# A change to a kernel

A Trainium2 kernel in raw Bass. Each change is traced through the code before it is run; then its result is given, and at the end why.

## The inputs

From the reference program:

~~~python
D_MODEL = 1024
BATCH = 1
SEQ = 256
DEPTH = 2
DEC_BATCH = 8
DEC_SEQ = 1
PAST_LEN = 256
PAGE_SIZE = 128
D_POOL = D_MODEL // 2
POOL_WINDOWS = (2, 4, 8, 16)
POOL_GROUP = D_POOL // len(POOL_WINDOWS)
POOL_HIST = max(POOL_WINDOWS) - 1
D_CONV = D_MODEL // 2
CONV_WIDTH = 3
HEAD_DIM = 64
N_HEADS = D_MODEL // HEAD_DIM
N_KV = 4
GROUP = N_HEADS // N_KV
D_ATTN = N_HEADS * HEAD_DIM
D_KV = N_KV * HEAD_DIM
ROT_DIM = HEAD_DIM // 4
ROPE_THETA = 500000.0
CMP_LEN = 32
CMP_STRIDE = 16
SEL_LEN = 64
N_SEL = 8
WINDOW = 512
Q_BLOCK = 64
FORCE_SCORE = 1.0e4
LN_EPS = 1e-5
ALPHA = (2 * DEPTH) ** 0.25
BETA = (8 * DEPTH) ** -0.25
IN_SIZES = (D_POOL, D_POOL,
            D_CONV, D_CONV, D_CONV, D_CONV,
            D_ATTN, D_KV, D_KV, D_KV, D_KV, D_KV, D_KV, 3 * N_HEADS, D_ATTN,
            3 * D_MODEL)
D_IN = sum(IN_SIZES)
kernel_name = 'nsa_pool_conv_gated_hybrid_step'
~~~

The reference program's inputs, by name, type and shape:

~~~text
x_prompt: float32 [1, 256, 1024]
x_sample: float32 [8, 1, 1024]
cache_k_cmp: float32 [2, 20, 128, 4, 64]
cache_v_cmp: float32 [2, 20, 128, 4, 64]
cache_k_sel: float32 [2, 20, 128, 4, 64]
cache_v_sel: float32 [2, 20, 128, 4, 64]
page_table: int32 [8, 2]
state_k_win: float32 [2, 8, 256, 4, 64]
state_v_win: float32 [2, 8, 256, 4, 64]
state_pool: float32 [2, 8, 15, 512]
state_conv: float32 [2, 8, 2, 512]
w_in: float32 [2, 1024, 9776]
pool_w: float32 [2, 4, 128, 128]
pool_scale: float32 [2, 512]
conv_w: float32 [2, 3, 512]
cmp_pe: float32 [2, 2, 32, 64]
cmp_w: float32 [2, 2, 2048, 64]
proj_a: float32 [2, 512, 1024]
proj_b: float32 [2, 512, 1024]
proj_c: float32 [2, 1024, 1024]
w_out: float32 [2, 1024, 1024]
ln_g: float32 [2, 1024]
ln_b: float32 [2, 1024]
~~~

## The kernel

This version passes the check below. Parts that the changes do not touch are left out, as marked.

~~~python
from contextlib import ExitStack
import numpy as np
import concourse.bass as bass
from concourse import mybir
F32 = mybir.dt.float32
F32R = mybir.dt.float32r
BF16 = mybir.dt.bfloat16
I32 = mybir.dt.int32
ALU = mybir.AluOpType
ACT = mybir.ActivationFunctionType
AX_X = mybir.AxisListType.X
P = 128
DEPTH = 2
D_MODEL = 1024
SEQ = 256
NB = 8
T = SEQ + NB
PAST = 256
KEYS = PAST + 1
HD = 64
HEADS = 16
PAIRS = HEADS // 2
GP = 2
R = 4
CT = 16
TAPS = 32
CMP_CACHED = NB * 2 * 4 * P // 2
CMP_OWN = 2 * 4 * SEQ // 2
NC = 15
KT8 = D_MODEL // P
ALPHA = (2 * DEPTH) ** 0.25
EPS = 1e-5
QK = HD ** -0.5
MASKED = -1.0e30
FLOOR = -1.0e29
WINDOWS = (2, 4, 8, 16)
HIST = 15
KC, VC, KS, KW, VS, VW, Q, NG = 0, 2, 4, 6, 8, 10, 12, 20
PU, CB, CC, CX, PZ, CZ, AZ = 21, 25, 29, 33, 37, 41, 45
KEPT = 53
LATE = 38
Y_A_HI, Y_B_HI, Y_C_HI, M_HI = VS, CZ, KC, AZ
LATE_PV = 46
ROPED = [KS, KS + 1, KW, KW + 1] + list(range(Q, Q + 8))
ROPE_PAIRS = [KS, KW] + list(range(Q, Q + 8, 2))
RING = 5
K_HI, Q_HI = 2, 6
WARM = 11
PRM = {}
# ... lines 50 to 54 left out
N_PRM = _at
CST = {}
# ... lines 57 to 61 left out
    CST[_name] = (_at, _n)
    _at += _n
N_CST = _at
ST_PP, ST_PS, ST_CP, ST_CS, N_ST = 0, 60, 540, 548, 612
FIRST_TILES = [*range(KC, VS), *range(Q, NG + 1), *range(VS, Q), *range(NG + 1, 25)]
COMPRESS_STEPS = (
    {16: [("cmp_k", 0)], 18: [("cmp_sum", 0), ("cmp_v", 0)], 19: [("cmp_rope", 0)], 21: [("cmp_sum", 1)]},
    {10: [("cmp_k", 0)], 12: [("cmp_v", 0)], 13: [("cmp_sum", 0)], 16: [("cmp_rope", 0)], 18: [("cmp_sum", 1)]})
AFTER_PLACE = {
    8: [("cmp_swap", 0)], 9: [("rope", 0)], 10: [("cmp_swap", 1)], 11: [("rope", 1)], 13: [("rope", 2)],
# ... lines 72 to 74 left out
AFTER_OUT = {1: [("shift", 0)], 3: [("square", 0), ("square", 1)], 4: [("square", 2), ("square", 3)],
             5: [("square", 4)], 6: [("square", 5)]}
def make_order(l):
    order = []
    for n, tile in enumerate(FIRST_TILES):
        order += [("dense", tile)] + AFTER_PLACE.get(n, [])
# ... lines 81 to 84 left out
    for p in range(PAIRS):
# ... lines 86 to 88 left out
        for g2 in range(2):
# ... lines 90 to 100 left out
                order.append(("q_split", p + 1))
            if u in CMP_PV_AFTER:
                order.append(("cmp_pv", CMP_PV_AFTER.index(u)))
            if g2 and p > 0:
                order.append(("pv", p - 1))
            if g2:
                order.append(("scale", u))
            if g2 and p > 0:
                order.append(("pv_out", p - 1))
            if u in POOL_AFTER:
                order.append(("pool", POOL_AFTER.index(u)))
    order += [("turn", HEADS - 2), ("one_cmp_scores", 0), ("one_scores", 0), ("dense", 41), ("turn", HEADS - 1),
              ("dense", 42), ("pv", PAIRS - 1), ("pv_out", PAIRS - 1), ("one_turn", 0), ("conv", 0), ("dense", 43), ("one_pv", 0), ("conv", 1),
              ("dense", 44), ("conv", 2), ("dense", 45), ("one_scores", 1), ("dense", 46), ("one_turn", 1),
              ("one_cmp_turn", 0), ("conv", 3), ("dense", 47), ("one_pv", 1), ("silu", 0), ("mix", 0),
              ("dense", 48), ("one_out", 0), ("silu", 1), ("mix", 1), ("dense", 49), ("conv", 4), ("mix", 2),
# ... lines 117 to 133 left out
POOL_AFTER = (2, 3, 4, 6, 7, 9, 10, 12)
CMP_PV_AFTER = (3, 5)
GATE_RING = 3
COPIES = 4
Y_PARTS = [(CB, Y_B_HI, 4), (PU, Y_A_HI, 4)] + [(Q + 2 * n, Y_C_HI + 2 * n, 2) for n in range(4)]
ORDERS = [make_order(l) for l in range(DEPTH)]
STEPS = [(l, step, i) for l in range(DEPTH) for step, i in ORDERS[l]]
_silu = [s for s in ORDERS[0] if s[0] == "silu" or s[0] == "dense" and s[1] >= AZ]
SIGMOIDS, SIGMOIDS_BEFORE = len(_silu), {s: n + 1 for n, s in enumerate(_silu)}
SLOTS_OF_STEP = {"dense": 1, "cmp_k": 1, "cmp_v": 1, "gate": 1, "merge": 2, "out": 1, "pre_k": 1, "pre_v": 1}
COMPRESS = ("cmp_k", "cmp_v", "pre_k", "pre_v")
SLOT_OF, SLOTS, SPLIT_SLOTS = {}, 0, []
# ... lines 146 to 151 left out
SPLIT_NO = {n: d for d, n in enumerate(SPLIT_SLOTS)}
SPLITS = len(SPLIT_SLOTS)
HI_RING = 3
D0, D1, SA, SB, PT0, PT1, OT, MI = range(8)
def banks_of(l, step, i):
    if step in ("pre_k", "pre_v"):
        return [] if i else [(PT0, PT1)[step == "pre_v"]]
    if l and step in ("cmp_k", "cmp_v"):
# ... lines 160 to 168 left out
    if step in ("turn", "cmp_pv"):
# ... lines 170 to 188 left out
def plan_fills():
    fill, total = {}, [0] * 8
    for l, step, i in STEPS:
        for j, b in enumerate(banks_of(l, step, i)):
            total[b] += 1
            fill[l, step, i, j] = (b, total[b])
    return fill
FILL = plan_fills()
BY_SLOT = set(SLOTS_OF_STEP)
def filled_count(l, step, i, j):
    bank, k = FILL[l, step, i, j]
    return bank, sum(1 for (_, s, _, _), (b, m) in FILL.items() if b == bank and m <= k and s not in BY_SLOT)
def plan_splits():
    split = {}
    for l, step, i in STEPS:
        if (l, step, i) in SLOT_OF and step not in COMPRESS:
# ... lines 205 to 216 left out
SPLIT_AT = plan_splits()
SWAP_AFTER = {SLOT_OF[l, "dense", n + 1] + 1: (l, n) for l in range(DEPTH) for n in [KC, VC] + ROPE_PAIRS}
PARAMS_AT = {SLOT_OF[l, "dense", RING]: l for l in range(DEPTH)}
CROSS_AFTER = {SLOT_OF[l, step, 0] + l: (l, n) for l in range(DEPTH) for n, step in enumerate(("cmp_k", "cmp_v"))}
ROPE_Z = [0, 2, 0, 2, 4, 6]
VECTOR_STEPS = 100
def trunk(nc, x_in, weights, params, consts, pages, kcmp, vcmp, ksel, vsel, kwin, vwin,
          y_out, kv_out, state_out, kwin_out, vwin_out):
    n_pool = kcmp.shape[1]
    with ExitStack() as ctx:
        def sb(name, shape, dt=F32):
            return ctx.enter_context(nc.sbuf_tensor(name, shape, dt))
        def sem(name):
            return ctx.enter_context(nc.semaphore(name))
        bank = [ctx.enter_context(nc.psum_tensor(f"bank{b}", [P, 512], F32)) for b in range(8)]
        def shared(name, shape, at, dt=F32R):
            return nc.alloc_sbuf_tensor_at(name, shape, dt, offset=at)
# ... lines 234 to 248 left out
        cache_a = sb("cache_a", [P, 10 * GP * PAST])
        cache_b = sb("cache_b", [P, 10 * GP * PAST])
        prm = sb("prm", [P, N_PRM])
        cst = sb("cst", [P, N_CST])
        page = sb("page", [1, NB * 2], I32)
        mask_pick = sb("mask_pick", [P, 2, P], BF16)
        mask_rows = sb("mask_rows", [P, HD], BF16)
        ones = sb("ones", [P, P])
        less_ones = sb("less_ones", [P, P])
        eps = sb("eps", [P, 1])
        v_rows = sb("v_rows", [P, 2, 4 * P])
# ... lines 260 to 273 left out
        probs_t = sb("probs_t", [P, 2, 2, 384])
# ... lines 275 to 291 left out
        NE = HIST + SEQ
# ... lines 293 to 307 left out
        cmp_o = [[flat[:, at + j * GP * SEQ:at + (j + 1) * GP * SEQ].rearrange("p (g t) -> p g t", g=GP)
                  for j in range(2)] for flat, at in ((hk, 0), (mf, KT8 * T - 2 * GP * SEQ))]
# ... lines 310 to 314 left out
        own_rows = [c[:, CMP_CACHED:CMP_CACHED + CMP_OWN].rearrange("p (s u m) -> p s u m", s=KT8, u=2)
                    for c in (cache_a, cache_b)]
        p_one = probs_flat[:, 0:2 * KEYS].rearrange("p (a n) -> p a n", a=2)
        p_one_t = probs_t[:, :, :, :].rearrange("p a b n -> p (a b n)")[:, 0:4 * P].rearrange("p (a n) -> p a n", a=2)
        o_one = probs_flat[:, 768:768 + 2 * GP * P]
        cmp_view = [c[:, 0:CMP_CACHED].rearrange("p (s t) -> p s t", t=4 * HD) for c in (cache_a, cache_b)]
        k_one = cache_a[:, 0:NB * GP * KEYS].rearrange("p (b g t) -> p b g t", b=NB, g=GP)
        v_one = cache_b[:, 0:NB * 2 * 2 * P].rearrange("p (b t n) -> p b t n", b=NB, t=2)
        def c(name):
            at, n = CST[name]
            return cst[:, at:at + n]
        def pr(name, i=0, n=None):
            at, size = PRM[name]
            return prm[:, at + i:at + i + (size if n is None else n)]
        ident, perm = c("ident"), c("perm")
        consts_loaded, pages_loaded = sem("consts_loaded"), sem("pages_loaded")
        x_loaded = [sem(f"x_pair{k}_loaded") for k in range(KT8 // 2)]
        params_loaded = sem("params_loaded")
        landed = [sem(f"weight_landed{s}") for s in range(RING)]
        cmp_k_landed, cmp_v_landed = sem("cmp_k_landed"), sem("cmp_v_landed")
# ... lines 335 to 337 left out
        x_ready = sem("x_ready")
# ... lines 339 to 345 left out
        tables_ready = sem("tables_ready")
        ones_ready = sem("ones_ready")
        vector_step = sem("vector_step")
        roped = sem("roped")
        z_clear = sem("z_clear")
        rope_landed = [sem(f"rope_halves{u}_landed") for u in range(len(ROPE_PAIRS))]
        own_landed = [sem("own_k_halves_landed"), sem("own_v_halves_landed")]
        cmp_in_ready, cmp_swapped = sem("cmp_in_ready"), sem("cmp_swapped")
# ... lines 354 to 383 left out
        def wait_slot(eng, l, step, i, j=None):
            s = SLOT_OF[l, step, i] + (SLOTS_OF_STEP[step] - 1 if j is None else j)
            eng.wait_ge(slots_done, RING + s + 1)
        def wait_filled(eng, l, step, i, j=0):
            b, k = filled_count(l, step, i, j)
            eng.wait_ge(filled[b], k)
        def wait_emptied(eng, l, step, i, j=0):
            b, k = FILL[l, step, i, j]
            eng.wait_ge(emptied[b], k)
        @block.sync
        def _(sp):
            def load(row, i):
                return sp.dma_start(ring[:, i % RING, :, :], weights[row].rearrange("a p (k n) -> (a p) k n", k=KT8)
                                    ).then_inc(landed[i % RING], 16)
# ... lines 398 to 420 left out
            def cross(l, which):
                for j in range(1 if l else 2):
                    wait_emptied(sp, l, ("cmp_k", "cmp_v")[which], 0, j)
                if l:
                    wait_emptied(sp, l - 1, ("pre_k", "pre_v")[which], 0)
                for at in (0, HD):
                    sp.dma_start(other[HD - at:2 * HD - at, which], halves[at:at + HD, which]
                                 ).then_inc(other_landed[which], 16)
# ... lines 429 to 433 left out
            for n in range(2, SLOTS):
# ... lines 435 to 442 left out
                if n in PARAMS_AT:
                    l = PARAMS_AT[n]
                    sp.wait_ge(x_ready, (l + 1) * (KT8 // 2))
                    sp.dma_start(prm[:, :], params[l]).then_inc(params_loaded, 16)
            for k in range(KT8 // 2):
# ... lines 448 to 455 left out
        def _(pool):
            pool.dma_start(page[:, :], pages).then_inc(pages_loaded, 16)
            pool.memset(ones[:, :], 1.0 / D_MODEL).then_inc(ones_ready, 1)
            pool.memset(eps[:, :], EPS)
            pool.memset(zf, 0.0).then_inc(z_clear, 1)
            for which in range(2):
                pool.memset(own_rows[which][:, :, 1, :], 0.0)
            for t in (kc_all, vc_all, kc_bd):
                dims = " ".join("abcd"[:len(t.shape) - 1])
                pool.memset(t[tuple(slice(None) for _ in t.shape)].rearrange(f"p {dims} -> p ({dims})"), 0.0)
            pool.memset(p_cmp[:, :], 0.0)
            pool.memset(less_ones[:, :], -1.0 / D_MODEL)
            pool.wait_ge(landed[RING - 1], 16)
            pool.dma_start(cst[:, :], consts).then_inc(consts_loaded, 16)
            pool.wait_ge(consts_loaded, 16)
            pool.tensor_copy(mask_pick[:, :, :], c("mask_pick").rearrange("p (a n) -> p a n", a=2))
            pool.tensor_copy(mask_rows[:, :], c("mask_rows")).then_inc(tables_ready, 1)
            pool.wait_ge(pages_loaded, 16)
            def load_pages(l, cache, dst_of, landed_sem):
                with pool.Fori(0, NB) as b:
                    for half in range(2):
                        pg = pool.value_load(page[0:1, bass.ds(b * 2 + half, 1)], min_val=0, max_val=n_pool - 1)
                        pool.dma_start(dst_of(b, half), cache[bass.ds(l, 1), bass.ds(pg, 1)].rearrange(
                            "a b p n -> (a b p) n" if len(cache.shape) == 4 else "a b p g n -> (a b p) g n")
                            ).then_inc(landed_sem, 16)
            def cmp_dst(view):
                return lambda b, half: view[:, bass.ds(b * 2 + half, 1), :].rearrange("p s t -> p (s t)")
            def go():
                pool.sem_inc(pool_goes, 1)
            for l in range(DEPTH):
                if l == 0:
                    pool.wait_ge(x_ready, KT8 // 2)
                    go()
                    load_pages(l, kcmp, cmp_dst(cmp_view[0]), cmp_k_landed)
                    load_pages(l, vcmp, cmp_dst(cmp_view[1]), cmp_v_landed)
                pool.wait_ge(roped, l * len(ROPED) + 4)
                go()
                pool.dma_start(kv_out[bass.ds(l, 1), :, 0:VS].rearrange("a p n t -> (a p) n t"), h[:, 0:VS, :]
                               ).then_inc(k_stored, 16)
                pool.wait_ge(max_ready, l * HEADS + 2)
                wait_slot(pool, l, "cmp_k", 0)
                go()
                load_pages(l, ksel, lambda b, half: k_one[:, bass.ds(b, 1), :, half * P:half * P + P].rearrange(
# ... lines 499 to 502 left out
                pool.dma_start(kv_out[bass.ds(l, 1), :, VS:Q].rearrange("a p n t -> (a p) n t"), h[:, VS:Q, :]
                               ).then_inc(v_stored, 16)
                wait_slot(pool, l, "cmp_v", 0)
                go()
                load_pages(l, vsel, lambda b, half: v_one[:, bass.ds(b, 1), half, :].rearrange(
# ... lines 508 to 552 left out
                               vwin[bass.ds(l, 1)].rearrange("a p n -> (a p) n")).then_inc(win_v_landed, 16)
                if l + 1 < DEPTH:
                    wait_filled(pool, l, "one_scores", 1)
                    wait_emptied(pool, l, "merge", 0)
                    go()
                    load_pages(l + 1, kcmp, cmp_dst(cmp_view[0]), cmp_k_landed)
                    wait_filled(pool, l, "one_pv", 1)
                    go()
                    load_pages(l + 1, vcmp, cmp_dst(cmp_view[1]), cmp_v_landed)
                for i in range(1, KT8 - 1):
# ... lines 563 to 566 left out
                    go()
                    pool.tensor_tensor(z_sum, z_sum if i > 1 else z[:, 0, :], z[:, i, :], ALU.add).then_inc(z_summed, 1)
                    pool.wait_ge(squared, l * KT8 + i + 1)
                    go()
                    pool.tensor_tensor(h[:, 0, :], h[:, 0, :], h[:, i, :], ALU.add).then_inc(squares_summed, 1)
                    pool.wait_ge(z_summed, l * (KT8 - 2) + i)
                    pool.wait_ge(squares_summed, l * (KT8 - 2) + i)
            wait_emptied(pool, DEPTH - 1, "out", KT8 - 1)
            go()
            pool.tensor_tensor(z_all, z_sum, z[:, KT8 - 1, :], ALU.add).then_inc(all_summed, 1)
            pool.wait_ge(win_copied, 2 * COPIES * DEPTH * 16)
            pool.wait_ge(k_stored, DEPTH * 16)
# ... lines 579 to 581 left out
        def _(pe):
            pe.sem_inc(slots_done, RING)
            def keep_warm(times, columns):
                for n in range(times):
                    pe.matmul(bank[OT][:, 0:columns], ones[:, :], c("rope_c")[:, 0:columns] if columns > P else ones[:, :],
                              start=True, stop=True)
            pe.wait_ge(ones_ready, 1)
            keep_warm(WARM, P)
            for l in range(DEPTH):
                def weight(i):
                    s = i % RING
                    pe.wait_ge(landed[s], (i // RING + 1) * 16)
                    return ring[:, s]
                def split_weight_at(i):
                    d = SPLIT_NO[i]
                    pe.wait_ge(w_lo_ready, d + 1)
                    return w_hi[:, d % HI_RING], w_lo[:, i % RING]
                def out_bank(step, i, j=0):
                    b, k = FILL[l, step, i, j]
                    if k > 1:
                        pe.wait_ge(emptied[b], k - 1)
                    return bank[b]
                def done(ins, step, i, j=0):
                    b, _ = FILL[l, step, i, j]
                    ins.then_inc(filled[b], 1)
                def product(out, w, rhs, k0=0, kn=KT8, ready=None):
                    w_high, w_rest = w
                    for k in range(kn):
                        if ready:
                            ready(k)
                        high, rest = rhs(k)
                        pe.matmul(out, w_high[:, k0 + k, :], high, start=(k == 0), stop=False)
                        pe.matmul(out, w_rest[:, k0 + k, :], high, start=False, stop=False)
                        ins = pe.matmul(out, w_high[:, k0 + k, :], rest, start=False, stop=(k == kn - 1))
                    return ins
                def own_scores(out, n, keys):
                    for q in range(2):
                        for gp in range(GP):
                            for b4 in range(4):
                                b = 4 * q + b4
                                ins = pe.matmul(out[32 * b4:32 * b4 + 32, 0:n], q_pad[:, b, gp, :], keys(b, gp),
                                                start=(q == 0 and gp == 0), stop=(q == 1 and gp == 1),
                                                skip_group_check=True)
                    return ins
                def cached_tap(out, w, which, tap):
                    return pe.matmul(out[:, 0:CMP_CACHED // KT8].rearrange("p (n m) -> p n m", m=32), w[:, tap, :],
                                     tap_view[which][:, tap], start=(tap == 0), stop=(tap == KT8 - 1))
                def x_tile(k):
                    return x_hi[:, k, :], x_lo[:, k, :]
# ... lines 631 to 655 left out
                for step, i in ORDERS[l]:
                    if step == "dense":
# ... lines 658 to 660 left out
                        elif i == 0:
# ... lines 662 to 674 left out
                            for n in range(2):
                                for k in range(KT8):
                                    if n == 0 and k % 2 == 0:
                                        pe.wait_ge(x_ready, l * (KT8 // 2) + k // 2 + 1)
                                    ins = pe.matmul(outs[n], ws[n][0][:, k, :], x_lo[:, k, :], start=False,
                                                    stop=(k == KT8 - 1))
                                ins.then_inc(slots_done, 1)
                    elif step == "v_rows":
                        if l == 0 and i == 0:
                            pe.wait_ge(tables_ready, 1)
                        if i == 0:
                            for n in (VW, VW + 1):
# ... lines 687 to 696 left out
                                               v_new_c[:, gp, :, :].rearrange("p a b -> p (a b)"), ident)
                        done(ins, step, i)
                    elif step == "gates":
                        wait_emptied(pe, l, "dense", NG)
                        out = out_bank(step, i)
                        for qi in range(2):
                            pe.transpose(out[:, qi * P:qi * P + P], h[:, NG, (1 - qi) * P:(2 - qi) * P], ident)
# ... lines 704 to 707 left out
                    elif step in ("pre_k", "pre_v"):
                        which = int(step == "pre_v")
                        if i == 0:
                            pre_bank = out_bank(step, 0)
                            pe.wait_ge(cmp_v_landed if which else cmp_k_landed, (l + 2) * 16 * 2 * NB)
                            pre_w = weight(SLOT_OF[l, step, 0])
                        ins = cached_tap(pre_bank, pre_w, which, i)
                        if i == KT8 - 1:
                            ins.then_inc(slots_done, 1)
                    elif step in ("cmp_k", "cmp_v"):
                        which = int(step == "cmp_v")
                        outs = [out_bank(step, i, j) for j in range(1 if l else 2)]
                        if l == 0:
                            pe.wait_ge(cmp_v_landed if which else cmp_k_landed, 16 * 2 * NB)
                        pe.wait_ge(cmp_in_ready, 2 * l + 1 + which)
                        pe.wait_ge(cmp_swapped, 2 * l + 1 + which)
                        w = weight(SLOT_OF[l, step, i])
                        own = own_rows[which]
# ... lines 726 to 778 left out
                        def factors(rows, part):
                            q_high, k_high = z_r[rows, Q_HI + i % 2, :], z_r[rows, K_HI:K_HI + 4, :]
                            q_rest, k_rest = h_r[rows, tile, :], h_r[rows, KS:KS + 4, :]
                            return ((q_high, k_high), (q_rest, k_high), (q_high, k_rest))[part]
                        def late_scores(g2, br, part):
                            q_of, k_of = factors(slice(g2 * HD, g2 * HD + HD), part)
                            return pe.matmul(late[g2][:, br * 2 * P:(br + 1) * 2 * P], q_of[:, P:2 * P],
                                             k_of[:, 2 * br + gp, 0:2 * P], start=(br == 0 and part == 0), stop=False,
                                             skip_group_check=True)
                        def early_scores(g2, part):
                            q_of, k_of = factors(slice(g2 * HD, g2 * HD + HD), part)
                            return pe.matmul(early[:, g2 * 2 * P:(g2 + 1) * 2 * P].rearrange("p (a n) -> p a n", a=2),
                                             q_of[:, 0:P], k_of[:, gp:gp + 3:2, 0:P],
                                             start=(g2 == 1 and part == 0), stop=False, skip_group_check=True)
                        def masked(blocks, g2, half):
                            rows = slice(g2 * HD, g2 * HD + HD)
                            return pe.matmul(blocks[:, :, half * HD:half * HD + HD], mask_pick[rows, half, :],
                                             mask_rows[rows, :].unsqueeze(1).to_broadcast([HD, blocks.shape[1], HD]),
                                             start=False, stop=(half == 1), skip_group_check=True)
# ... lines 798 to 841 left out
                                if gp == GP - 1:
                                    done(ins, step, i, j)
                    elif step == "pv":
                        gp, r = i // R, i % R
                        if i == 0:
                            wait_emptied(pe, l, "v_rows", 0)
                            wait_emptied(pe, l, "v_rows", 1)
                        out = out_bank(step, i)
                        for br in range(2):
                            for g2 in range(2):
                                wait_emptied(pe, l, "turn", 2 * i + g2, br)
                            for half, (q0, k0) in enumerate(((0, 0), (P, SEQ))):
                                for g2 in range(2):
                                    col = br * 256 + (2 * gp + g2) * HD
                                    ins = pe.matmul(out[g2 * HD:g2 * HD + HD, q0:SEQ], v_rows[:, half, col:col + HD],
                                                    probs_t[:, g2, br, k0:k0 + SEQ - q0],
                                                    start=(br == 0 and half == 0), stop=(br == 1 and half == 1), skip_group_check=True)
                        done(ins, step, i)
                    elif step == "one_cmp_scores":
                        out = out_bank(step, i)
# ... lines 862 to 943 left out
                        def merge_tile(k):
                            return h_r[:, M_HI + k, :], m_lo[:, k, :]
# ... lines 946 to 991 left out
        def _(act):
            def round_weight(slot, d):
                act.activation(w_hi[:, d % HI_RING], ring[:, slot % RING], ACT.Copy).then_inc(w_hi_ready, 1)
# ... lines 995 to 1003 left out
            for l in range(DEPTH):
                def emptied_by(ins, step, i, j=0):
                    ins.then_inc(emptied[FILL[l, step, i, j][0]], 1)
                def cached_out(layer, step, which):
                    b = FILL[layer, step, 0, 0][0]
                    src = bank[b][:, :].rearrange("p (b t g n) -> p t b g n", b=NB, t=2, g=4)
                    for t in range(2):
                        ins = act.activation(halves[:, which, 0:NB, :, 8 * t:8 * t + 8], src[:, t], ACT.Copy)
                    ins.then_inc(emptied[b], 1)
                def round_next(step, i, which=None):
                    for n, d in enumerate(SPLIT_AT.get((l, step, i), [])):
                        if which is not None and n != which:
                            continue
                        slot = SPLIT_SLOTS[d]
                        act.wait_ge(landed[slot % RING], (slot // RING + 1) * 16)
                        if d >= HI_RING:
                            act.wait_ge(slots_done, RING + SPLIT_SLOTS[d - HI_RING] + 1)
                        round_weight(slot, d)
                for step, i in ORDERS[l]:
                    if step != "norm":
                        round_next(step, i)
                    if step == "dense":
                        wait_slot(act, l, step, i)
                        if i == LATE:
                            act.wait_ge(pooled, 4 * (l + 1))
                        if i == LATE_PV:
                            wait_filled(act, l, "pv", PAIRS - 1)
                        src = bank[FILL[l, step, i, 0][0]][:, 0:T]
                        if i >= AZ:
                            act.activation(h[:, i, :], src, ACT.Sigmoid).then_inc(sigmoids, 1)
# ... lines 1034 to 1084 left out
                    elif step == "exp":
                        p, g2 = divmod(i, 2)
                        act.wait_ge(max_ready, l * HEADS + i + 1)
                        if p:
                            wait_filled(act, l, "turn", i - 2, 1)
                        late = bank[(SA, SB)[g2]][:, :]
                        early = bank[MI][:, g2 * 2 * P:(g2 + 1) * 2 * P]
# ... lines 1092 to 1101 left out
                                emptied_by(ins, "scores", p, 2)
                    elif step == "turn":
                        wait_filled(act, l, step, i, 0)
                        if i >= 2:
                            wait_filled(act, l, "pv", i // 2 - 1)
                        emptied_by(act.activation(probs_t[:, i % 2, 0, :], bank[PT0][:, 0:384], ACT.Copy), step, i, 0)
                        wait_filled(act, l, step, i, 1)
                        emptied_by(act.activation(probs_t[:, i % 2, 1, :], bank[PT1][:, 0:384], ACT.Copy), step, i, 1)
                    elif step == "cmp_pv":
                        act.wait_ge(k_stored, (l + 1) * 16)
                        for j in range(2):
# ... lines 1113 to 1181 left out
        def _(dve):
            def rest_of_weight(slot, d):
                dve.tensor_tensor(w_lo[:, slot % RING], ring[:, slot % RING], w_hi[:, d % HI_RING].bitcast(F32),
                                  ALU.subtract).then_inc(w_lo_ready, 1)
            def rest_of_input(k):
                dve.tensor_tensor(x_lo[:, 2 * k:2 * k + 2, :], m[:, 2 * k:2 * k + 2, :],
                                  x_hi[:, 2 * k:2 * k + 2, :].bitcast(F32), ALU.subtract).then_inc(x_ready, 1)
# ... lines 1189 to 1195 left out
            for l in range(DEPTH):
                steps = [0]
                def link(ins):
                    steps[0] += 1
                    ins.then_inc(vector_step, 1)
                    dve.wait_ge(vector_step, l * VECTOR_STEPS + steps[0])
                def emptied_by(ins, step, i, j=0):
                    ins.then_inc(emptied[FILL[l, step, i, j][0]], 1)
                    wait_emptied(dve, l, step, i, j)
                def rest_next(step, i, which=None):
                    for n, d in enumerate(SPLIT_AT.get((l, step, i), [])):
                        if which is not None and n != which:
                            continue
                        dve.wait_ge(w_hi_ready, d)
                        rest_of_weight(SPLIT_SLOTS[d], d)
                for step, i in ORDERS[l]:
# ... lines 1212 to 1215 left out
                        emptied_by(dve.tensor_tensor(h[:, i, :], h[:, i, :], bank[FILL[l, step, i, 0][0]][:, 0:T],
                                                     ALU.mult), step, i)
                    if step == "gate_in":
                        wait_emptied(dve, l, "dense", NG)
                        for q in range(2):
                            ins = dve.tensor_tensor(
                                gate_d[0:48, q:NB:2, :],
# ... lines 1223 to 1226 left out
                    if step == "rope":
                        first, at = ROPE_PAIRS[i], ROPE_Z[i]
                        if l == 0 and i == 0:
                            dve.wait_ge(tables_ready, 1)
                        dve.wait_ge(rope_landed[i], (l + 1) * 4 * 16)
                        tiles, swapped = h[:, first:first + 2, :], z[:, at:at + 2, :]
                        dve.tensor_tensor(swapped, swapped, c("rope_s").unsqueeze(1).to_broadcast([P, 2, T]), ALU.mult)
                        link(dve.tensor_tensor(tiles, tiles, c("rope_c").unsqueeze(1).to_broadcast([P, 2, T]),
                                               ALU.mult))
                        dve.tensor_tensor(tiles, tiles, swapped, ALU.add).then_inc(roped, 2)
                        dve.wait_ge(roped, l * len(ROPED) + 2 * i + 2)
                    elif step == "v_new_in":
# ... lines 1239 to 1250 left out
                        emptied_by(dve.tensor_copy(gate[:, 96:99], bank[MI][:, 2 * P:2 * P + 3]), step, i)
                    elif step == "cmp_swap":
                        if i == 0:
                            dve.wait_ge(tables_ready, 1)
                            dve.wait_ge(params_loaded, (l + 1) * 16)
                        own = (cache_a, cache_b)[i][:, CMP_CACHED:CMP_CACHED + CMP_OWN].rearrange(
                            "p (s u g c) -> p u g c s", u=2, g=4, c=CT)
                        for n in range(2):
                            wait_emptied(dve, l, "dense", (KC, VC)[i] + n)
# ... lines 1260 to 1367 left out
                    elif step == "scale":
                        if i == HEADS // 2:
                            wait_slot(dve, l, "cmp_k", 0)
                            dve.tensor_copy(k_one[:, :, :, PAST], h[:, KS:KS + 2, SEQ:T].rearrange("p g b -> p b g")
                                            ).then_inc(k_new_ready, 1)
# ... lines 1373 to 1386 left out
                        ins.then_inc(probs_ready, 1)
                        dve.wait_ge(probs_ready, l * HEADS + i + 1)
                    elif step == "pv_out":
                        gp, r = i // R, i % R
                        wait_filled(dve, l, "pv", i)
                        wait_emptied(dve, l, "cmp_pv", r // 2, r % 2)
                        emptied_by(dve.tensor_tensor(h[:, Q + i, 0:SEQ], bank[OT][:, 0:SEQ], cmp_o[r // 2][r % 2][:, gp, :],
                                                     ALU.add), "pv", i)
                    elif step == "pool" and i == 0:
                        for n in (PU + 2, PU + 3):
                            wait_emptied(dve, l, "dense", n)
# ... lines 1398 to 1514 left out
                    elif step == "y":
                        src, _, tiles = Y_PARTS[i]
                        gates = CZ if i == 0 else AZ + 2 * (i - 2)
                        if i == 2:
                            wait_emptied(dve, l, "pv", PAIRS - 1)
                        ins = dve.tensor_tensor(h[:, src:src + tiles, :], h[:, src:src + tiles, :],
                                                h[:, gates:gates + tiles, :], ALU.mult)
                        ins.then_inc(y_ready, 1)
# ... lines 1523 to 1528 left out
                    elif step == "merge":
                        rest_next(step, i, 0)
                        if i % 2:
                            pair = slice(i - 1, i + 1)
                            dve.tensor_tensor(z[:, pair, :], x_hi[:, pair, :].bitcast(F32), x_lo[:, pair, :].bitcast(F32),
                                              ALU.add).then_inc(residual, 1)
                            dve.wait_ge(residual, l * (KT8 // 2) + i // 2 + 1)
                        for j in range(3):
# ... lines 1537 to 1573 left out
                        def center(first, n):
                            part = z[:, first:first + n, :]
                            dve.tensor_tensor(part, part, bank[SA][:, 0:T].unsqueeze(1).to_broadcast([P, n, T]),
                                              ALU.subtract).then_inc(centered, 1)
# ... lines 1578 to 1635 left out
    half = 8
# ... lines 1637 to 1639 left out
    for cos, sin, at in (("rope_c", "rope_s", pos), ("cmp_c", "cmp_s", cpos)):
# ... lines 1641 to 1643 left out
        for g2 in range(2):
# ... lines 1645 to 1649 left out
    for g2 in range(2):
# ... lines 1651 to 1655 left out
    row, col = q % HD, np.arange(HD)
# ... lines 1657 to 1672 left out
    for gp in range(GP):
# ... lines 1674 to 1679 left out
def kernel(**inputs):
# ... lines 1681 to 1683 left out
    D = DEPTH
    def tiles(w):
        _, kk, n = w.shape
        return w.reshape(D, kk // P, P, n // P, P).transpose(0, 3, 2, 1, 4).reshape(D, n // P, P, kk // P * P)
    sizes = (512, 512, 512, 512, 512, 512, 1024, 256, 256, 256, 256, 256, 256, 48, 1024, 3072)
    at = dict(zip(("pu", "pz", "cb", "cc", "cx", "cz", "q", "kc", "vc", "ks", "vs", "kw", "vw", "ng", "az", "mg"),
                  np.concatenate([[0], np.cumsum(sizes)[:-1]])))
# ... lines 1691 to 1693 left out
    def part(name, n):
        return w_in[:, :, at[name]:at[name] + n]
# ... lines 1696 to 1707 left out
    dense = np.concatenate([first, second], axis=1)
# ... lines 1709 to 1713 left out
    def by_part(v, n):
        return v.reshape(D, n, P).transpose(0, 2, 1)
# ... lines 1716 to 1725 left out
    def cache_cols(v):
        return v.reshape(D, pool_n, P, GP, P).transpose(0, 1, 4, 3, 2)
    def cache_chunks(v):
        return v.reshape(D, pool_n, KT8, 2, KT8, 4, HD).transpose(0, 1, 3, 6, 4, 5, 2).reshape(D, pool_n, P, 4 * HD)
# ... lines 1730 to 1741 left out
    for name in arrays:
        arrays[name] = np.ascontiguousarray(arrays[name])
        args.append(nc.dram_tensor(name + "_dram", arrays[name].shape, mybir.dt.from_np(arrays[name].dtype),
                                   kind="ExternalInput").ap())
    for name, shape in outs.items():
        args.append(nc.dram_tensor(name + "_dram", shape, F32, kind="ExternalOutput").ap())
# ... lines 1748 to 1754 left out
    def p_of(v):
        return v[:, 0:SEQ].reshape(D, 1, SEQ, 4, HD)
    def s_of(v):
        return v[:, SEQ:T].reshape(D, NB, 1, 4, HD)
# ... lines 1759 to 1771 left out
~~~

## The check

Each version is built for the chip and then run in the instruction-level simulator with its race detector on. The run must end, and the outputs must be finite and agree with the reference within bounds. A version can fail by a data race, a semaphore race, a deadlock, NaN or inf, wrong values, a read of memory that it has not written, or a refusal by the build. The simulator fills memory that was never written with NaN and refuses most reads of bytes that still belong to an earlier tile.

## Change 1, to the kernel above

~~~diff
--- before.py
+++ after.py
@@ -41,6 +41,7 @@
 LATE = 38
 Y_A_HI, Y_B_HI, Y_C_HI, M_HI = VS, CZ, KC, AZ
 LATE_PV = 46
+LAST_PV = PAIRS // 2 - 1
 ROPED = [KS, KS + 1, KW, KW + 1] + list(range(Q, Q + 8))
 ROPE_PAIRS = [KS, KW] + list(range(Q, Q + 8, 2))
 RING = 5
@@ -62,10 +63,11 @@
     CST[_name] = (_at, _n)
     _at += _n
 N_CST = _at
+N_ROPE = 2 * T
 ST_PP, ST_PS, ST_CP, ST_CS, N_ST = 0, 60, 540, 548, 612
 FIRST_TILES = [*range(KC, VS), *range(Q, NG + 1), *range(VS, Q), *range(NG + 1, 25)]
 COMPRESS_STEPS = (
-    {16: [("cmp_k", 0)], 18: [("cmp_sum", 0), ("cmp_v", 0)], 19: [("cmp_rope", 0)], 21: [("cmp_sum", 1)]},
+    {15: [("cmp_k", 0)], 17: [("cmp_v", 0)], 18: [("cmp_sum", 0)], 19: [("cmp_rope", 0)], 21: [("cmp_sum", 1)]},
     {10: [("cmp_k", 0)], 12: [("cmp_v", 0)], 13: [("cmp_sum", 0)], 16: [("cmp_rope", 0)], 18: [("cmp_sum", 1)]})
 AFTER_PLACE = {
     8: [("cmp_swap", 0)], 9: [("rope", 0)], 10: [("cmp_swap", 1)], 11: [("rope", 1)], 13: [("rope", 2)],
@@ -101,16 +103,16 @@
                 order.append(("q_split", p + 1))
             if u in CMP_PV_AFTER:
                 order.append(("cmp_pv", CMP_PV_AFTER.index(u)))
-            if g2 and p > 0:
-                order.append(("pv", p - 1))
+            if g2 and p > 0 and p % 2 == 0:
+                order.append(("pv", p // 2 - 1))
             if g2:
                 order.append(("scale", u))
-            if g2 and p > 0:
-                order.append(("pv_out", p - 1))
+            if g2 and p > 0 and p % 2 == 0:
+                order.append(("pv_out", p // 2 - 1))
             if u in POOL_AFTER:
                 order.append(("pool", POOL_AFTER.index(u)))
     order += [("turn", HEADS - 2), ("one_cmp_scores", 0), ("one_scores", 0), ("dense", 41), ("turn", HEADS - 1),
-              ("dense", 42), ("pv", PAIRS - 1), ("pv_out", PAIRS - 1), ("one_turn", 0), ("conv", 0), ("dense", 43), ("one_pv", 0), ("conv", 1),
+              ("dense", 42), ("pv", LAST_PV), ("pv_out", LAST_PV), ("one_turn", 0), ("conv", 0), ("dense", 43), ("one_pv", 0), ("conv", 1),
               ("dense", 44), ("conv", 2), ("dense", 45), ("one_scores", 1), ("dense", 46), ("one_turn", 1),
               ("one_cmp_turn", 0), ("conv", 3), ("dense", 47), ("one_pv", 1), ("silu", 0), ("mix", 0),
               ("dense", 48), ("one_out", 0), ("silu", 1), ("mix", 1), ("dense", 49), ("conv", 4), ("mix", 2),
@@ -316,6 +318,9 @@
                     for c in (cache_a, cache_b)]
         p_one = probs_flat[:, 0:2 * KEYS].rearrange("p (a n) -> p a n", a=2)
         p_one_t = probs_t[:, :, :, :].rearrange("p a b n -> p (a b n)")[:, 0:4 * P].rearrange("p (a n) -> p a n", a=2)
+        beside = CMP_CACHED + P
+        probs_t_of = [probs_t[:, 0], probs_t[:, 1]] + [
+            c[:, beside:beside + 768].rearrange("p (a n) -> p a n", a=2) for c in (cache_a, cache_b)]
         o_one = probs_flat[:, 768:768 + 2 * GP * P]
         cmp_view = [c[:, 0:CMP_CACHED].rearrange("p (s t) -> p s t", t=4 * HD) for c in (cache_a, cache_b)]
         k_one = cache_a[:, 0:NB * GP * KEYS].rearrange("p (b g t) -> p b g t", b=NB, g=GP)
@@ -327,7 +332,8 @@
             at, size = PRM[name]
             return prm[:, at + i:at + i + (size if n is None else n)]
         ident, perm = c("ident"), c("perm")
-        consts_loaded, pages_loaded = sem("consts_loaded"), sem("pages_loaded")
+        rope_tables_loaded, consts_loaded, pages_loaded = (
+            sem("rope_tables_loaded"), sem("consts_loaded"), sem("pages_loaded"))
         x_loaded = [sem(f"x_pair{k}_loaded") for k in range(KT8 // 2)]
         params_loaded = sem("params_loaded")
         landed = [sem(f"weight_landed{s}") for s in range(RING)]
@@ -347,7 +353,7 @@
         ones_ready = sem("ones_ready")
         vector_step = sem("vector_step")
         roped = sem("roped")
-        z_clear = sem("z_clear")
+        z_clear, own_clear = sem("z_clear"), sem("own_clear")
         rope_landed = [sem(f"rope_halves{u}_landed") for u in range(len(ROPE_PAIRS))]
         own_landed = [sem("own_k_halves_landed"), sem("own_v_halves_landed")]
         cmp_in_ready, cmp_swapped = sem("cmp_in_ready"), sem("cmp_swapped")
@@ -464,12 +470,9 @@
                 dims = " ".join("abcd"[:len(t.shape) - 1])
                 pool.memset(t[tuple(slice(None) for _ in t.shape)].rearrange(f"p {dims} -> p ({dims})"), 0.0)
             pool.memset(p_cmp[:, :], 0.0)
-            pool.memset(less_ones[:, :], -1.0 / D_MODEL)
+            pool.memset(less_ones[:, :], -1.0 / D_MODEL).then_inc(own_clear, 1)
             pool.wait_ge(landed[RING - 1], 16)
-            pool.dma_start(cst[:, :], consts).then_inc(consts_loaded, 16)
-            pool.wait_ge(consts_loaded, 16)
-            pool.tensor_copy(mask_pick[:, :, :], c("mask_pick").rearrange("p (a n) -> p a n", a=2))
-            pool.tensor_copy(mask_rows[:, :], c("mask_rows")).then_inc(tables_ready, 1)
+            pool.dma_start(cst[:, 0:N_ROPE], consts[:, 0:N_ROPE]).then_inc(rope_tables_loaded, 16)
             pool.wait_ge(pages_loaded, 16)
             def load_pages(l, cache, dst_of, landed_sem):
                 with pool.Fori(0, NB) as b:
@@ -480,14 +483,16 @@
                             ).then_inc(landed_sem, 16)
             def cmp_dst(view):
                 return lambda b, half: view[:, bass.ds(b * 2 + half, 1), :].rearrange("p s t -> p (s t)")
+            pool.wait_ge(x_ready, KT8 // 2)
+            load_pages(0, kcmp, cmp_dst(cmp_view[0]), cmp_k_landed)
+            pool.dma_start(cst[:, N_ROPE:N_CST], consts[:, N_ROPE:N_CST]).then_inc(consts_loaded, 16)
+            load_pages(0, vcmp, cmp_dst(cmp_view[1]), cmp_v_landed)
+            pool.wait_ge(consts_loaded, 16)
+            pool.tensor_copy(mask_pick[:, :, :], c("mask_pick").rearrange("p (a n) -> p a n", a=2))
+            pool.tensor_copy(mask_rows[:, :], c("mask_rows")).then_inc(tables_ready, 1)
             def go():
                 pool.sem_inc(pool_goes, 1)
             for l in range(DEPTH):
-                if l == 0:
-                    pool.wait_ge(x_ready, KT8 // 2)
-                    go()
-                    load_pages(l, kcmp, cmp_dst(cmp_view[0]), cmp_k_landed)
-                    load_pages(l, vcmp, cmp_dst(cmp_view[1]), cmp_v_landed)
                 pool.wait_ge(roped, l * len(ROPED) + 4)
                 go()
                 pool.dma_start(kv_out[bass.ds(l, 1), :, 0:VS].rearrange("a p n t -> (a p) n t"), h[:, 0:VS, :]
@@ -553,6 +558,10 @@
                                vwin[bass.ds(l, 1)].rearrange("a p n -> (a p) n")).then_inc(win_v_landed, 16)
                 if l + 1 < DEPTH:
                     wait_filled(pool, l, "one_scores", 1)
+                    go()
+                    for which in range(2):
+                        ins = pool.memset(own_rows[which][:, :, 1, :], 0.0)
+                    ins.then_inc(own_clear, 1)
                     wait_emptied(pool, l, "merge", 0)
                     go()
                     load_pages(l + 1, kcmp, cmp_dst(cmp_view[0]), cmp_k_landed)
@@ -697,6 +706,8 @@
                                                v_new_c[:, gp, :, :].rearrange("p a b -> p (a b)"), ident)
                         done(ins, step, i)
                     elif step == "gates":
+                        if l == 0:
+                            pe.wait_ge(consts_loaded, 16)
                         wait_emptied(pe, l, "dense", NG)
                         out = out_bank(step, i)
                         for qi in range(2):
@@ -842,20 +853,24 @@
                                 if gp == GP - 1:
                                     done(ins, step, i, j)
                     elif step == "pv":
-                        gp, r = i // R, i % R
                         if i == 0:
                             wait_emptied(pe, l, "v_rows", 0)
                             wait_emptied(pe, l, "v_rows", 1)
                         out = out_bank(step, i)
-                        for br in range(2):
-                            for g2 in range(2):
-                                wait_emptied(pe, l, "turn", 2 * i + g2, br)
-                            for half, (q0, k0) in enumerate(((0, 0), (P, SEQ))):
+                        for pair in (2 * i, 2 * i + 1):
+                            gp, at = pair // R, pair % 2 * SEQ
+                            for br in range(2):
                                 for g2 in range(2):
-                                    col = br * 256 + (2 * gp + g2) * HD
-                                    ins = pe.matmul(out[g2 * HD:g2 * HD + HD, q0:SEQ], v_rows[:, half, col:col + HD],
-                                                    probs_t[:, g2, br, k0:k0 + SEQ - q0],
-                                                    start=(br == 0 and half == 0), stop=(br == 1 and half == 1), skip_group_check=True)
+                                    wait_emptied(pe, l, "turn", 2 * pair + g2, br)
+                                for half, (q0, k0) in enumerate(((0, 0), (P, SEQ))):
+                                    for g2 in range(2):
+                                        col = br * 256 + (2 * gp + g2) * HD
+                                        turned = probs_t_of[(2 * pair + g2) % 4]
+                                        ins = pe.matmul(out[g2 * HD:g2 * HD + HD, at + q0:at + SEQ],
+                                                        v_rows[:, half, col:col + HD],
+                                                        turned[:, br, k0:k0 + SEQ - q0],
+                                                        start=(br == 0 and half == 0), stop=(br == 1 and half == 1),
+                                                        skip_group_check=True)
                         done(ins, step, i)
                     elif step == "one_cmp_scores":
                         out = out_bank(step, i)
@@ -1027,7 +1042,7 @@
                         if i == LATE:
                             act.wait_ge(pooled, 4 * (l + 1))
                         if i == LATE_PV:
-                            wait_filled(act, l, "pv", PAIRS - 1)
+                            wait_filled(act, l, "pv", LAST_PV)
                         src = bank[FILL[l, step, i, 0][0]][:, 0:T]
                         if i >= AZ:
                             act.activation(h[:, i, :], src, ACT.Sigmoid).then_inc(sigmoids, 1)
@@ -1102,11 +1117,12 @@
                                 emptied_by(ins, "scores", p, 2)
                     elif step == "turn":
                         wait_filled(act, l, step, i, 0)
-                        if i >= 2:
-                            wait_filled(act, l, "pv", i // 2 - 1)
-                        emptied_by(act.activation(probs_t[:, i % 2, 0, :], bank[PT0][:, 0:384], ACT.Copy), step, i, 0)
+                        if i >= 4:
+                            wait_filled(act, l, "pv", i // 4 - 1)
+                        turned = probs_t_of[i % 4]
+                        emptied_by(act.activation(turned[:, 0, :], bank[PT0][:, 0:384], ACT.Copy), step, i, 0)
                         wait_filled(act, l, step, i, 1)
-                        emptied_by(act.activation(probs_t[:, i % 2, 1, :], bank[PT1][:, 0:384], ACT.Copy), step, i, 1)
+                        emptied_by(act.activation(turned[:, 1, :], bank[PT1][:, 0:384], ACT.Copy), step, i, 1)
                     elif step == "cmp_pv":
                         act.wait_ge(k_stored, (l + 1) * 16)
                         for j in range(2):
@@ -1216,6 +1232,8 @@
                         emptied_by(dve.tensor_tensor(h[:, i, :], h[:, i, :], bank[FILL[l, step, i, 0][0]][:, 0:T],
                                                      ALU.mult), step, i)
                     if step == "gate_in":
+                        if l == 0:
+                            dve.wait_ge(consts_loaded, 16)
                         wait_emptied(dve, l, "dense", NG)
                         for q in range(2):
                             ins = dve.tensor_tensor(
@@ -1227,7 +1245,7 @@
                     if step == "rope":
                         first, at = ROPE_PAIRS[i], ROPE_Z[i]
                         if l == 0 and i == 0:
-                            dve.wait_ge(tables_ready, 1)
+                            dve.wait_ge(rope_tables_loaded, 16)
                         dve.wait_ge(rope_landed[i], (l + 1) * 4 * 16)
                         tiles, swapped = h[:, first:first + 2, :], z[:, at:at + 2, :]
                         dve.tensor_tensor(swapped, swapped, c("rope_s").unsqueeze(1).to_broadcast([P, 2, T]), ALU.mult)
@@ -1251,8 +1269,8 @@
                         emptied_by(dve.tensor_copy(gate[:, 96:99], bank[MI][:, 2 * P:2 * P + 3]), step, i)
                     elif step == "cmp_swap":
                         if i == 0:
-                            dve.wait_ge(tables_ready, 1)
                             dve.wait_ge(params_loaded, (l + 1) * 16)
+                        dve.wait_ge(own_clear, l + 1)
                         own = (cache_a, cache_b)[i][:, CMP_CACHED:CMP_CACHED + CMP_OWN].rearrange(
                             "p (s u g c) -> p u g c s", u=2, g=4, c=CT)
                         for n in range(2):
@@ -1387,11 +1405,13 @@
                         ins.then_inc(probs_ready, 1)
                         dve.wait_ge(probs_ready, l * HEADS + i + 1)
                     elif step == "pv_out":
-                        gp, r = i // R, i % R
                         wait_filled(dve, l, "pv", i)
-                        wait_emptied(dve, l, "cmp_pv", r // 2, r % 2)
-                        emptied_by(dve.tensor_tensor(h[:, Q + i, 0:SEQ], bank[OT][:, 0:SEQ], cmp_o[r // 2][r % 2][:, gp, :],
-                                                     ALU.add), "pv", i)
+                        for pair in (2 * i, 2 * i + 1):
+                            gp, r = pair // R, pair % R
+                            wait_emptied(dve, l, "cmp_pv", r // 2, r % 2)
+                            ins = dve.tensor_tensor(h[:, Q + pair, 0:SEQ], bank[OT][:, pair % 2 * SEQ:(pair % 2 + 1) * SEQ],
+                                                    cmp_o[r // 2][r % 2][:, gp, :], ALU.add)
+                        emptied_by(ins, "pv", i)
                     elif step == "pool" and i == 0:
                         for n in (PU + 2, PU + 3):
                             wait_emptied(dve, l, "dense", n)
@@ -1516,7 +1536,7 @@
                         src, _, tiles = Y_PARTS[i]
                         gates = CZ if i == 0 else AZ + 2 * (i - 2)
                         if i == 2:
-                            wait_emptied(dve, l, "pv", PAIRS - 1)
+                            wait_emptied(dve, l, "pv", LAST_PV)
                         ins = dve.tensor_tensor(h[:, src:src + tiles, :], h[:, src:src + tiles, :],
                                                 h[:, gates:gates + tiles, :], ALU.mult)
                         ins.then_inc(y_ready, 1)
~~~

### Trace

1. The hunks, in diff order:
- `LAST_PV = 3` and `N_ROPE = 2*T = 528` are added.
- Layer 0 compress steps move to places 15 and 17, with `cmp_sum 0` at 18.
- `pv`/`pv_out` cover two pairs, with indices 0..3.
- `probs_t_of` has four slots; two lie in `cache_a`/`cache_b`.
- New semaphores `rope_tables_loaded` and `own_clear`. The `cst` load is split in two, and the table copies move behind the page loads.
- Layer 0's first `go()` is gone. A second `own_rows` memset with its own `go()` appears.
- `gates` and `gate_in` wait on `consts_loaded`.
- The `pv` matmuls fill bank OT by halves. ACT `turn` uses four slots.
- `rope` and `cmp_swap` change their waits. `pv_out` does two adds. The remaining waits name `LAST_PV`.

2. Size of the new slots. `CMP_CACHED = 8*2*4*128/2 = 4096`, `beside = 4224`, end 4992. Each cache has 10*2*256 = 5120 columns, so the access is in bounds. `k_one` ends at 8*2*257 = 4112 and `v_one` at 4096, so neither touches 4224:4992. `own_rows` spans 4096:5120 and does overlap. The type is F32, as for `probs_t`. Each slot is [128, 2, 384], matching `bank[PT0][:, 0:384]`.

3. Can ACT's turn 2 overwrite own rows still being read? PE reads them in `cmp_k`/`cmp_v`, at places 15 and 17, before the pair loop. ACT first does `wait_filled(act, l, step, i, 0)` for turn 2, which PE increments later in program order. The Trainium skill's TensorE page states that matmuls complete in program order, so this wait covers the reads. DVE's writes of `own` were already ordered before PE by `cmp_in_ready`.

4. Slot reuse. The loop tail issues `("turn", HEADS - 2)` and turn 15, so turn u-2 is the position consistent with the old `pv p-1` at u=2p+1 needing turn 2p-1; the line itself is left out.
- First: p=2, u=5, `pv 0` needs turns 0..3, and turn 3 belongs to u=5. Turn 4 writes slot 0 after `wait_filled(pv, 4//4-1 = 0)`.
- Middle: p=4, u=9, `pv 1` needs turns 4..7. Turn 8 waits for `pv 1`.
- Last loop trip: p=6, u=13, `pv 2` needs 8..11. Turns 12..15 wait for `pv 2`, and `pv 3` stands after turn 15 in the tail.

Indices 0..3 are each issued once. PE's `wait_emptied(... "turn", 2*pair+g2, br)` covers RAW on all four slots. No cycle appears: turn 4 follows `pv 0` on PE.

5. Accumulation in one bank. Pair 2i writes columns 0:256 and pair 2i+1 writes 256:512, 2048 bytes in all, exactly one bank. Would the second pair's `start` destroy the first? The Trainium skill's PSUM page says it clears bits over the bank's written quadrants, not data. The `pair` loop is outermost, so the first pair's last matmul (br=1, half=1) has been issued already. g2=0 and g2=1 use partitions 0:64 and 64:128, separate quadrants. Within a pair, half 1 touches only 128:256 of the region, which the start matmul wrote. The sums hold.

6. `pv_out`. i=0 reads OT 0:256 with `cmp_o[0][0]` and 256:512 with `cmp_o[0][1]`; i=3 gives pairs 6, 7, gp=1, r=2, 3. `cmp_pv` 0 follows u=3 and 1 follows u=5; `pv_out 1`, the first needing index 1, is at u=9. One increment sits on the second add; ACT/DVE are strict FIFO by the TensorE page, and the code then waits on that increment. Each add has one PSUM input. Pair 6 is now read from `mf` later than before, next to pair 7's tail read. Whether anything writes its j=0 part in between is in left-out lines; pair 7's part of the same buffer was already needed that late.

7. Zeroing for layer 1. Slots 2 and 3 dirty the `u=1` columns, which the change zeroes again. PE runs `one_scores 1` after `pv 3`; pool does `wait_filled(pool, l, "one_scores", 1)`, then memsets both `u=1` parts and increments `own_clear` to 2. The u=1 columns start at 4160, past `k_one`'s 4112, so live keys are untouched. ACT's last copies are ordered through turn `emptied`, then `pv`, then `filled`. DVE waits `own_clear >= l+1` in both `cmp_swap` steps, so layer 1 needs 2. This memset precedes layer 0's norm sums on pool, which layer 1's input needs, so SP's layer 1 swaps also come after it. The u=0 columns are rewritten by `cmp_swap`, as they had to be before, since new inputs arrive each layer.

8. First clear. `less_ones` carries `own_clear`, after the memsets of own rows, `kc_all`, `vc_all`, `kc_bd` and `p_cmp`. Does its completion cover them? The GPSIMD page says consecutive instructions do not synchronise cores, but each core starts N+1 after finishing its share of N. Completion needs all eight cores, so the earlier shares are done.

9. Constants. `rope` waits `rope_tables_loaded`; that N_ROPE covers exactly `rope_c` and `rope_s` depends on the left-out order of the `CST` table. PE's identity use in `gates` waits `consts_loaded`; `v_rows` waits `tables_ready`, set by pool after `consts_loaded`. DVE's later `cmp_rope` use is covered if `gate_in` precedes it, a position in left-out lines. A wide `keep_warm` would read `rope_c`, but the printed call, `keep_warm(WARM, P)`, reads only `ones`. For ACT reads of `cst` nothing is printed.

10. Deadlock of the moved loads? Pool needs `landed[4]`, `pages_loaded` and `x_ready >= 4`, none of which depends on constants: `x_ready` comes from the input splitting. Then `kcmp`, the constants, `vcmp` and the copies follow, so PE's waits in `gates`, `v_rows` and `cmp_v` are all met. The `consts_loaded` semaphore has one DMA, so 16 means complete.

11. SP keys. Places 0..15 take slots 0..15, so layer 0 `cmp_k` is slot 16 and `CROSS_AFTER` has key 16. Tile 19 is at place 15, so `SWAP_AFTER` also has key 16. Would both run? The dicts are separate, but the dispatch is left out (swap and lines 435 to 442). With two plain tests both run, in either order: `cmp_k` needs only `cmp_swap` results and pages, not rope pair 18. `cmp_v` becomes slot 19, with two dense steps between, the earlier spacing. The layer 1 order already puts `cmp_v` before `cmp_sum 0`.

12. `go()` counts. One is removed at the start and one added late in layer 0, so the intermediate values of `pool_goes` fall by one. No printed line waits on it; a hidden waiter would be shifted.

13. Weighing: no printed line gives a certain fault. The riskiest new access is ACT's copy into `cache_a`/`cache_b` at 4224:4992, closed before by the turn `filled` wait and after by `own_clear`. Among the open points are the shared SP key 16, hidden constant readers and the table layout. The forecast is that the version passes.

Verdict before the run: it passes the check (chance of passing: 73 in 100).

### Result

The version passed the check. It also gave the right result on a Trainium2 chip.

## Why change 1 passed

A near version failed with a data race:

~~~text
RaceCondition: Single-core race (core 0)
WRITE(cache_a) without proper synchronization with prior op WRITE(cache_a) which is Pool instruction #9, but this WRITE is only synchronized with Pool instructions through #8.
Prior Instruction I-607 :  PL Memset out=[dt.float32@cache_a_set+4160:[[5120, 128], [128, 8], [1, 64]]] mode=Const constant=0 
Current Instruction I-9764 : DVE TensorCopy out=[dt.float32@cache_a_set+4160:[[5120, 128], [16, 4], [1, 2], [128, 8]]] in=[dt.float32@prm_set+32:[[1120, 128], [0, 4], [1, 16]]]  update:S[cmp_in_ready]++1
~~~

From that version to this one:

~~~diff
--- before.py
+++ after.py
@@ -471,5 +471,5 @@
                 pool.memset(t[tuple(slice(None) for _ in t.shape)].rearrange(f"p {dims} -> p ({dims})"), 0.0)
             pool.memset(p_cmp[:, :], 0.0)
-            pool.memset(less_ones[:, :], -1.0 / D_MODEL)
+            pool.memset(less_ones[:, :], -1.0 / D_MODEL).then_inc(own_clear, 1)
             pool.wait_ge(landed[RING - 1], 16)
             pool.dma_start(cst[:, 0:N_ROPE], consts[:, 0:N_ROPE]).then_inc(rope_tables_loaded, 16)
@@ -1271,6 +1271,5 @@
                         if i == 0:
                             dve.wait_ge(params_loaded, (l + 1) * 16)
-                        if l == DEPTH - 1:
-                            dve.wait_ge(own_clear, DEPTH - 1)
+                        dve.wait_ge(own_clear, l + 1)
                         own = (cache_a, cache_b)[i][:, CMP_CACHED:CMP_CACHED + CMP_OWN].rearrange(
                             "p (s u g c) -> p u g c s", u=2, g=4, c=CT)
~~~

Layer 0's `cmp_swap` was most easily broken. It writes own rows that Pool zeroes at start-up, and the change removes `dve.wait_ge(tables_ready, 1)` there. In the kernel before the change, that wait ordered DVE behind the memsets, because Pool issued its table copies after them and put `tables_ready` on the last copy.

The new protection is `own_clear`: `pool.memset(less_ones[:, :], -1.0 / D_MODEL).then_inc(own_clear, 1)` follows both own-row memsets, and each `cmp_swap` does `dve.wait_ge(own_clear, l + 1)`.

The near version lacked that increment and waited only when `l == DEPTH - 1`. Its message names a Pool memset of `cache_a` at 4160, the `u=1` half of `own_rows[0]`, and a DVE `TensorCopy` there, ordered only through Pool #8. The memset is #9, directly after an instruction DVE is ordered behind. That fits `pool.memset(zf, 0.0).then_inc(z_clear, 1)`, and #9 must be the start-up memset, since ten Pool memsets are issued at start-up before the new one. The swap is layer 0's, since layer 1's already waited for the new memset, which Pool issues later. The rule, from the message, is that a write must be synchronised with another engine's earlier write to the same bytes.

In layer 1 the value 2 also waits for the new memset, which re-zeroes what turn slots 2 and 3 left in those columns.

The trace in hindsight. The forecast was right. Steps 7 and 8 decided it: both `cmp_swap` steps wait for `own_clear`, and the increment on `less_ones` covers the start-up memsets. They did not say that the removed `tables_ready` wait had done this job in layer 0.

Step 4 is false in "Last loop trip: p=6, u=13". With `PAIRS` = 8 the last trip is p=7, which emits no `pv`; p=6 is the last trip that does. The slot reuse is unaffected.

Steps 4, 6, 9, 11 and 12 rested partly on left-out lines: turn positions, writers of `mf`, the constant layout and its readers, SP's handling of key 16, and waits on `pool_goes`. The pass shows that none of these doubts failed in the check. The step 13 closure of the new slots stands.

To carry over. When a change drops a wait on a late semaphore such as `tables_ready`, list every earlier Pool write that this wait also ordered, and check that the replacement is incremented once those writes are complete and awaited before the next access to those bytes, and again in each layer for which Pool writes them anew.
